# A change to a kernel

A Trainium2 kernel in Tile. Each change is traced through the code before it is run; then its result is given, and at the end why.

## The inputs

From the reference program:

~~~python
D_MODEL = 1024
BATCH = 1
SEQ = 512
DEPTH = 1
HEAD_DIM = 64
MOBA_HEADS = 8
MOBA_BLOCK = 256
MOBA_TOPK = 3
DSA_HEADS = 8
DSA_MAX_TOPK = 256
IDX_HEADS = 8
IDX_DIM = 64
N_GROUPS = 4
EXPERTS_PER_GROUP = 8
N_EXPERTS = N_GROUPS * EXPERTS_PER_GROUP
EXPERT_TOPK = 2
EXPERT_FF = 512
DISPATCH_BLOCK = 256
Q_CHUNK = 128
ROPE_THETA = 10000.0
RMS_EPS = 1e-6
NEG = -1e30
MOBA_WIDTH = MOBA_HEADS * HEAD_DIM
DSA_WIDTH = DSA_HEADS * HEAD_DIM
IDX_SCALE = (IDX_HEADS * IDX_DIM) ** -0.5
IN_SIZES = (MOBA_WIDTH,) * 3 + (DSA_WIDTH,) * 3 + (IDX_HEADS * IDX_DIM, IDX_DIM, IDX_HEADS, D_MODEL, D_MODEL)
IN_COLS = sum(IN_SIZES)
SPLIT_POINTS = tuple(int(v) for v in np.cumsum(IN_SIZES)[:-1])
kernel_name = "hybrid_moba_dsa_hier_moe_block"
_drawn_inputs = setup_inputs
def setup_inputs(seed: int = 0) -> dict:
    key = jax.random.key(seed)
    ks = jax.random.split(key, 16)
    nrm = jax.random.normal
    f32 = jnp.float32
    return {
        "x": nrm(ks[0], (BATCH, SEQ, D_MODEL), f32),
        "g_mix": 1.0 + 0.02 * nrm(ks[1], (DEPTH, D_MODEL), f32),
        "w_in": nrm(ks[2], (DEPTH, D_MODEL, IN_COLS), f32) * D_MODEL ** -0.5,
        "w_proj_a": nrm(ks[3], (DEPTH, MOBA_WIDTH, D_MODEL), f32) * MOBA_WIDTH ** -0.5,
        "w_proj_b": nrm(ks[4], (DEPTH, DSA_WIDTH, D_MODEL), f32) * DSA_WIDTH ** -0.5,
        "w_out": nrm(ks[5], (DEPTH, D_MODEL, D_MODEL), f32) * D_MODEL ** -0.5,
        "g_ffn": 1.0 + 0.02 * nrm(ks[6], (DEPTH, D_MODEL), f32),
        "w_group": nrm(ks[7], (DEPTH, D_MODEL, N_GROUPS), f32) * D_MODEL ** -0.5,
        "b_group": 0.01 * nrm(ks[8], (DEPTH, N_GROUPS), f32),
        "w_expert": nrm(ks[9], (DEPTH, D_MODEL, N_EXPERTS), f32) * D_MODEL ** -0.5,
        "b_expert": 0.01 * nrm(ks[10], (DEPTH, N_EXPERTS), f32),
        "w1": nrm(ks[11], (DEPTH, N_EXPERTS, D_MODEL, EXPERT_FF), f32) * D_MODEL ** -0.5,
        "w3": nrm(ks[12], (DEPTH, N_EXPERTS, D_MODEL, EXPERT_FF), f32) * D_MODEL ** -0.5,
        "w2": nrm(ks[13], (DEPTH, N_EXPERTS, EXPERT_FF, D_MODEL), f32) * EXPERT_FF ** -0.5,
        "g_final": 1.0 + 0.02 * nrm(ks[14], (D_MODEL,), f32),
    }
def setup_inputs(seed=0):
    import zlib
    import numpy as np
    out = dict(_drawn_inputs(seed))
    spreads = {}
    factors = {'g_mix': 2.706, 'b_group': 15.181, 'b_expert': 14.289, 'g_final': 8.255, 'g_ffn': 4.466}
    for name, (base, spread) in spreads.items():
        noise = np.random.default_rng([zlib.crc32(name.encode()), seed]).standard_normal(out[name].shape)
        drawn = base * np.exp(spread * noise) if base else spread * noise
        out[name] = __import__('jax').numpy.asarray(drawn.astype(out[name].dtype))
    for name, factor in factors.items():
        out[name] = (out[name] * factor).astype(out[name].dtype)
    return out
~~~

## The kernel

This version passes the check below. Parts that the changes do not touch are left out, as marked.

~~~python
import math
from contextlib import ExitStack
import numpy as np
import concourse.bass as bass
import concourse.tile as tile
from concourse import mybir
from concourse._compat import with_exitstack
F32 = mybir.dt.float32
F32R = mybir.dt.float32r
BF16 = mybir.dt.bfloat16
F16 = mybir.dt.float16
I32 = mybir.dt.int32
U32 = mybir.dt.uint32
AF = mybir.ActivationFunctionType
ALU = mybir.AluOpType
AX = mybir.AxisListType
PSUM = bass.MemoryType.PSUM
P = 128
T = 512
D = 1024
NT = T // P
NK = D // P
DH = 64
NH = 8
TOPK = 128
NE = 32
NG = 4
EPG = 8
NL = 40
FF = 512
CAP = 32
QE = 4
NQ = NE // QE
PIECES = 24
REST = 6
CW = 256
EPS = 1e-6
NEG = -1e30
DROP = -3e38
BIGPOS = 1048576.0
IDX_SCALE = (8 * 64) ** -0.5
H2 = 1024.0
C_COLS = {}
def _const_block():
    parts = []
    def put(name, a):
        first = sum(p.shape[1] for p in parts)
        C_COLS[name] = (first, a.shape[1])
        parts.append(a.astype(np.float32))
    p = np.arange(P)[:, None]
    c = np.arange(P)[None, :]
    put("ident", (p == c) * 1.0)
    put("ones", np.ones((P, P)))
    put("slot", np.broadcast_to(np.arange(CAP)[None, :] - BIGPOS, (P, CAP)))
    put("iota", np.broadcast_to(np.arange(NE)[None, :], (P, NE)))
    put("tri", (p < c) * 1.0)
    return np.concatenate(parts, 1)
def _rope_block():
    inv = np.power(np.float32(10000.0), -np.arange(0, DH, 2, dtype=np.float32) / np.float32(DH))
    ang = np.arange(T, dtype=np.float32)[None, :] * inv.astype(np.float32)[:, None]
    cs = np.tile(np.repeat(np.cos(ang), 2, 0), (2, 1))
    sn = np.tile(np.stack([np.sin(ang), -np.sin(ang)], 1).reshape(DH, T), (2, 1))
    mask = np.zeros((P, T), np.float32)
    mask[:, T - P:] = np.where(np.arange(P)[None, :] <= np.arange(P)[:, None], 0.0, NEG)
    return np.stack([cs, sn, mask], 1).astype(np.float32)
CONST = _const_block()
ROPE = _rope_block()
CHUNKS = ["qi0", "qi1", "va0", "va1", "qa0", "ka0", "qa1", "ka1", "vb0", "vb1", "qb0", "kb0", "qb1", "kb1",
          "ga0", "ga1", "ga2", "ga3", "gb0", "gb1", "gb2", "gb3"]
BASE = {"qa": 0, "ka": 512, "va": 1024, "qb": 1536, "kb": 2048, "vb": 2560, "qi": 3072, "ki": 3584, "wi": 3648,
        "ga": 3656, "gb": 4680}
PAIRS = np.arange(DH).reshape(2, DH // 2).T.reshape(-1)
def _chunk_cols(name):
    base, n = BASE[name[:2]], int(name[2:])
    if name[0] in "qk":
        return (base + DH * (4 * n + np.arange(4))[:, None] + PAIRS[None, :]).reshape(-1)
    return base + CW * n + np.arange(CW)
PRIO = 500
SHARE = {"a0": (9.1, 4.4), "a1": (10.2, 3.4), "b0": (15.8, 6.3), "b1": (5, 3.7)}
RATIO = 0.55
N_RAW = 3
N_SLOTS, N_LEFT, N_RIGHT = 14, 3, 5
class Slots:
    def __init__(self):
        self.idle, self.held, self.count = [], {}, 0
    def add(self, pool, n, prefix):
        self.idle += [(pool, f"{prefix}{i}") for i in range(n)]
    def get(self, shape, dtype, name):
        assert self.idle, name
        assert math.prod(shape[1:]) * mybir.dt.size(dtype) <= 8192, (name, shape)
        place = self.idle.pop(0)
        self.count += 1
        t = place[0].tile(shape, dtype, tag=place[1], name=f"{name}_{self.count}")
        self.held[id(t)] = (place, t)
        return t
    def free(self, *tiles):
        for t in tiles:
            self.idle.append(self.held.pop(id(t))[0])
@with_exitstack
def layer_kernel(ctx: ExitStack, tc: tile.TileContext, xT, x, w_ki, w_ch, w_ab, w_out, g_mix, g_ffnk, g_fin, w_r, b_r,
                 w_e, const, rope, out):
    nc = tc.nc
    pe, act, dve, pool, sp = nc.tensor, nc.scalar, nc.vector, nc.gpsimd, nc.sync
    cp = ctx.enter_context(tc.tile_pool(name="cp", bufs=1))
    sm = ctx.enter_context(tc.tile_pool(name="sm", bufs=2))
    big = ctx.enter_context(tc.tile_pool(name="big", bufs=1))
    pm = ctx.enter_context(tc.tile_pool(name="pm", bufs=3, space=PSUM))
    pa = ctx.enter_context(tc.tile_pool(name="pa", bufs=2, space=PSUM))
    pt_ = ctx.enter_context(tc.tile_pool(name="pt_", bufs=2, space=PSUM))
    pb = ctx.enter_context(tc.tile_pool(name="pb", bufs=1, space=PSUM))
    S = Slots()
    S.add(big, N_SLOTS, "s")
    first_half = ExitStack()
    wp, t2r = [first_half.enter_context(tc.tile_pool(name=n, bufs=1, side="right")) for n in ("wp", "t2r")]
    upto_heads = ExitStack()
    c1, t2p = [upto_heads.enter_context(tc.tile_pool(name=n, bufs=1)) for n in ("c1", "t2p")]
    temps = {"r": (t2r, 8), "e": (t2p, 4), "p": (t2p, 3)}
    def t2(shape, dtype=F32, name="t2", tag="r"):
        return temps[tag][0].tile(shape, dtype, tag=tag, name=name, bufs=temps[tag][1])
    def small(shape, name, dtype=F32):
        return sm.tile(shape, dtype, tag=name, name=name)
    def bank(name="mm"):
        return pm.tile([P, 512], F32, tag="mm", name=name)
    def split(hi, lo, raw, eng):
        act.copy(hi, raw)
        eng.tensor_tensor(lo, raw, hi.bitcast(F32), ALU.subtract)
    def halves_of(hi, lo, src, place=None, engs=(dve, pool)):
        n = hi.shape[2]
        for a in range(0, NK, 4):
            raw = wp.tile([P, 4, n], F32, tag="raw", name="raw", bufs=N_RAW) if place is None else place[:, a:a + 4]
            sp.dma_start(out=raw, in_=src[:, a:a + 4])
            split(hi[:, a:a + 4], lo[:, a:a + 4], raw, engs[a // 4])
            yield
    def w_pair(n=CW):
        return [wp.tile([P, NK, n], F32R, tag=name, name=name, bufs=2) for name in ("wh", "wl")]
    def load_split(src, pair=None, place=None, engs=(dve, pool)):
        hi, lo = pair or w_pair()
        for _ in halves_of(hi, lo, src, place, engs):
            pass
        return hi, lo
    def w_out_raw(n, raw):
        for a in range(0, NK, 4):
            sp.dma_start(out=raw[:, a:a + 4], in_=w_out[n, :, a:a + 4])
        return raw
    def w_out_split(raw):
        hi, lo = [S.get([P, NK, CW], F32R, h) for h in ("woh", "wol")]
        for a in range(0, NK, 4):
            split(hi[:, a:a + 4], lo[:, a:a + 4], raw[:, a:a + 4], pool if a else dve)
        return hi, lo
    xg = cp.tile([P, NK], F32, name="xg")
    sp.dma_start(out=xg, in_=g_mix)
    raws = [S.get([P, NK, n], F32, "raw") for n in (P, CW)]
    wki = w_pair(P)
    load_ki = halves_of(*wki, w_ki, raws[0])
    xraw = [S.get([P, 4, T], F32, "xraw") for _ in range(2)]
    xh = [S.get([P, 4, T], F32R, "xh") for _ in range(2)]
    xl = [S.get([P, 4, T], F32R, "xl") for _ in range(2)]
    w_q0 = w_pair()
    load_q0 = halves_of(*w_q0, w_ch[CHUNKS.index("qa0")], raws[1])
    for k in range(NK):
        if k % 4 == 0:
            next(load_ki)
        r, h, l = xraw[k // 4][:, k % 4], xh[k // 4][:, k % 4], xl[k // 4][:, k % 4]
        sp.dma_start(out=r, in_=xT[:, k])
        act.activation(h, r, AF.Copy, scale=xg[:, k:k + 1])
        dve.scalar_tensor_tensor(l, r, xg[:, k:k + 1], h.bitcast(F32), ALU.mult, ALU.subtract)
        if k % 4 == 3:
            next(load_q0)
    S.free(*xraw, *raws)
    w_k0 = load_split(w_ch[CHUNKS.index("ka0")])
    cb = cp.tile([P, C_COLS["tri"][0]], F32, name="cb")
    sp.dma_start(out=cb, in_=const[:, :cb.shape[1]])
    def cst(name):
        a, n = C_COLS[name]
        return cb[:, a:a + n]
    ident, ones = cst("ident"), cst("ones")
    rc = c1.tile([P, 3, T], F32, name="rc")
    cosr, sinr, cmask = rc[:, 0], rc[:, 1], rc[:, 2]
    rbc = t2r.tile([P, T], F32, tag="rbc", name="rbc", bufs=1)
    xtok = [S.get([P, 2, D], F32, "xtok") for _ in range(2)]
    ssq = cp.tile([P, NT], F32, name="ssq")
    rstd = cp.tile([P, NT], F32, name="rstd")
    half = cp.tile([P, NT], F32, name="half")
    dve.memset(half, -0.5)
    junk = S.get([P, 2, D], F32, "junk")
    for t in range(NT):
        xt = xtok[t // 2][:, t % 2]
        sp.dma_start(out=xt, in_=x[t * P:(t + 1) * P])
        act.activation(junk[:, t % 2], xt, AF.Square, accum_out=ssq[:, t:t + 1])
    sp.dma_start(out=rc, in_=rope)
    dve.tensor_scalar(rstd, ssq, 1.0 / D, EPS, ALU.mult, ALU.add)
    pool.tensor_tensor(rstd, rstd, half, ALU.pow)
    in_order = ExitStack()
    in_order.enter_context(tc.manual_schedule(engines={mybir.EngineType.PE}))
    def xk(k, part):
        return (xh if part == 0 else xl)[k // 4][:, k % 4]
    def proj_T(w, col, ps, ks=range(NK), t0=0):
        hi, lo = w
        for k in ks:
            a, xhi, xlo, o = hi[:, k, col:col + P], xk(k, 0)[:, t0:], xk(k, 1)[:, t0:], ps[:, t0:]
            pe.matmul(o, a, xhi, start=k == 0, stop=False)
            pe.matmul(o, a, xlo, start=False, stop=False)
            pe.matmul(o, lo[:, k, col:col + P], xhi, start=False, stop=k == NK - 1)
            yield 0.64 * (T - t0) / T
    done, due = set(), [0.0]
    def run(gen, cost=1e9):
        due[0] += cost
        while due[0] > 0:
            c = next(gen, None)
            if c is None:
                due[0] = 0.0
            elif isinstance(c, str):
                done.add(c)
            else:
                due[0] -= c
    def run_to(gen, mark):
        while mark not in done:
            run(gen, 0.3)
        due[0] = 0.0
    def rope_of(ps, rows=P, t0=0):
        u, r, ps = t2([rows, T], name="ru")[:, t0:], t2([rows, T], name="r"), ps[:, t0:]
        rv = r[:, t0:]
        dve.tensor_tensor(rv, ps, sinr[:rows, t0:], ALU.mult)
        dve.stream_shuffle(u, rv, [i ^ 1 for i in range(32)])
        dve.tensor_tensor(ps, ps, cosr[:rows, t0:], ALU.mult)
        dve.tensor_tensor(rv, ps, u, ALU.add)
        return r
    def chunk(name):
        with tc.high_priority(PRIO):
            return load_split(w_ch[CHUNKS.index(name)], engs=(pool, pool))
    def first_token(name):
        return P if name[:2] == "qi" else 0
    def two_blocks(name):
        w, ps = chunk(name), []
        for b in range(2):
            ps.append(bank())
            yield from proj_T(w, b * P, ps[b], t0=first_token(name))
        return ps
    LOW, UPP = slice(0, 64), slice(64, 128)
    def q_stack(name, ps):
        qs = Q[name[1:]] = S.get([P, 4, T], F32R, name)
        for b in range(2):
            t0 = first_token(name)
            r = rope_of(ps[b], t0=t0)
            for j, h, l in ((2 * b, LOW, UPP), (2 * b + 1, UPP, LOW)):
                act.copy(qs[h, j, t0:], r[h, t0:])
                pool.tensor_tensor(qs[l, j, t0:], r[h, t0:], qs[h, j, t0:].bitcast(F32), ALU.subtract)
    def k_stack(name, ps):
        ks, klo = K[name[1:]] = [S.get([P, 4, T], F32R, n + name) for n in ("hi", "lo")]
        for b in range(2):
            r = rope_of(ps[b])
            for j, h, l in ((2 * b, LOW, UPP), (2 * b + 1, UPP, LOW)):
                act.copy(ks[h, j], r[h])
                act.copy(ks[l, j], r[h])
                for o in (h, l):
                    pool.tensor_tensor(klo[o, j], r[h], ks[h, j].bitcast(F32), ALU.subtract)
    def qk(*names):
        for name in names:
            ps = yield from two_blocks(name)
            (q_stack if name[0] == "q" else k_stack)(name, ps)
# ... lines 261 to 274 left out
    Q, K, V = {}, {}, {}
    psk = pb.tile([P, 512], F32, tag="o", name="psk")
# ... lines 277 to 281 left out
    ps_k = [pa.tile([P, 512], F32, tag="sc", name="ps_k") for _ in range(2)]
    run(proj_T(w_k0, 0, ps_k[0]))
    rps = pt_.tile([P, 512], F32, tag="tr", name="rps")
# ... lines 285 to 303 left out
    wi = c1.tile([P, NT, NH], F32, name="wi")
    bias_b = {i: c1.tile([P, (i + 1) * P], F32, name=f"bias{i}") for i in range(1, NT)}
# ... lines 306 to 324 left out
    def topk(i):
        sc = bias_b[i]
        for _ in range(TOPK // 8):
            m8 = small([P, 8], "m8")
            dve.max(m8, sc)
            dve.match_replace(sc, m8, sc, DROP)
        dve.tensor_scalar(sc, sc, DROP / 2, NEG, ALU.is_gt, ALU.mult)
    oT = {}
    def causal(i):
        return cmask[:, T - (i + 1) * P:]
    def sparse(i):
        return cmask[:, T - P:] if i == 0 else bias_b[i]
    def attend(quad, work):
# ... lines 338 to 342 left out
        es, pts, ops = {}, {}, {}
        def scores(pr, i):
# ... lines 345 to 347 left out
            for s in range(2):
                j = 2 * pr + s
                ps = pa.tile([P, 512], F32, tag="sc", name="ps")
# ... lines 351 to 360 left out
        def transposes(pr, i):
            n = (i + 1) * P
            pts[pr, i] = []
            for e in es.pop((pr, i)):
                tr = pt_.tile([P, 512], F32, tag="tr", name="tr")
                for kt in range(i + 1):
                    pe.transpose(tr[:, kt * P:(kt + 1) * P], e[:, kt * P:(kt + 1) * P], ident)
                pt = t2([P, T], name="pt", tag="p")
                act.copy(pt[:, :n], tr[:, :n])
                pts[pr, i].append(pt)
        def values(pr, i):
            if i == 0:
                ops[pr] = pb.tile([P, 512], F32, tag="o", name="ops")
# ... lines 374 to 395 left out
    def gate(w, b):
        ps = bank()
        yield from proj_T(w, b * P, ps)
        g = t2([P, T], name="g")
        dve.tensor_tensor(g, ps, rbc, ALU.mult)
        act.activation(g, g, AF.Tanh, scale=0.5)
        return g
    def branch_w(br, n, tag="wl"):
        with tc.high_priority(PRIO):
            both = wp.tile([P, 2, 4, CW], F32R, tag=tag, name="wab", bufs=2)
            raw = wp.tile([P, 4, CW], F32, tag="raw", name="raw", bufs=N_RAW)
            sp.dma_start(out=raw, in_=w_ab[br, n])
            split(both[:, 0], both[:, 1], raw, dve)
        return both
    def branch_out(wo, br, b):
        oh, ol = oT[br]
        py = bank()
        for k in range(4):
            a = wo[:, 0, k, b * P:(b + 1) * P]
            pe.matmul(py, a, oh[:, k], start=k == 0, stop=False)
            pe.matmul(py, a, ol[:, k], start=False, stop=False)
            pe.matmul(py, wo[:, 1, k, b * P:(b + 1) * P], oh[:, k], start=False, stop=k == 3)
            yield 0.64
        return py
    ma = []
    def merge_a():
        for n in range(4):
            wg, wo, gs = chunk(f"ga{n}"), branch_w(0, n), []
            for b in range(2):
                gs.append((yield from gate(wg, b)))
            for b in range(2):
                c, g = 2 * n + b, gs[b]
                py = yield from branch_out(wo, "a", b)
                if not ma:
                    ma.extend(S.get([P, 4, T], F32, "ma") for _ in range(2))
                dve.scalar_tensor_tensor(ma[c // 4][:, c % 4], g, 1.0, py, ALU.add, ALU.mult)
    gb = []
    wbs = []
    def gates_b():
        for n in range(4):
            wg = chunk(f"gb{n}")
            for b in range(2):
                gb.append((yield from gate(wg, b)))
        wbs.extend(branch_w(1, n, "wl" if n < 2 else "wh") for n in range(4))
    def together(g1, g2, share):
        owed = 0.0
        for c in g1:
            yield c
            owed += share
            while owed >= 1:
                owed -= 1
                c = next(g2, None)
                if c is not None:
                    yield c
        yield from g2
    def pair_of_outputs():
        return S.get([P, 4, T], F32R, "oh"), S.get([P, 4, T], F32R, "ol")
    def others():
# ... lines 454 to 459 left out
        yield from merge_a()
        S.free(*oT["a"])
        yield from qk("qb1", "kb1")
        yield "b1"
# ... lines 464 to 470 left out
    attend("a1", work)
    S.free(V["a"])
    run_to(work, "b0")
    oT["b"] = pair_of_outputs()
    for i in range(1, NT):
        topk(i)
    attend("b0", work)
    x2 = []
    def x2t(t):
        return x2[t // 2][:, t % 2]
    for t in range(NT):
        if t % 2 == 0:
            x2.append(S.get([P, 2, D], F32, "x2"))
        sp.dma_start(out=x2t(t), in_=x[t * P:(t + 1) * P])
    run_to(work, "b1")
    attend("b1", work)
    run_to(work, "end")
    S.free(V["b"], *xh, *xl)
    upto_heads.close()
    S.add(ctx.enter_context(tc.tile_pool(name="more0", bufs=1, reuse_waits="tile")), N_LEFT, "m0")
    todo = [(q, i) for q in range(NQ) for i in range(PIECES)]
    gfn, have, kept = [], {}, [0]
    def fetch(n):
        for _ in range(n):
            if not todo or len(S.idle) <= kept[0]:
                return
            if todo[0] == (NQ - 1, PIECES - 4) and not gfn:
                gfn.append(S.get([P, D], F32, "gfn"))
                sp.dma_start(out=gfn[0], in_=g_fin)
                if not S.idle:
                    return
            q, i = todo.pop(0)
            have[q, i] = S.get([P, QE * FF], F32, "we")
            sp.dma_start(out=have[q, i], in_=w_e[q, i])
    def spend(q, i):
        S.free(have.pop((q, i)))
        fetch(1)
    mt = [S.get([P, 2, NK, P], F32R, "mt") for _ in range(NT)]
    ws = []
    raws = [w_out_raw(n, S.get([P, NK, CW], F32, "wraw")) for n in range(2)]
    br = cp.tile([P, NL], F32, name="br")
    gfk = cp.tile([P, NK], F32, name="gfk")
    gf8 = cp.tile([P, NK], F32, name="gf8")
    early = S.get([P, NK * NL + P], F32, "early")
    wr, tri = early[:, :NK * NL].rearrange("p (k c) -> p k c", k=NK), early[:, NK * NL:]
    for dst, src in ((br, b_r), (gfk, g_ffnk), (wr, w_r), (tri, const[:, C_COLS["tri"][0]:])):
        sp.dma_start(out=dst, in_=src)
    dve.tensor_scalar(gf8, gfk, 1.0 / H2, None, ALU.mult)
    for k in range(NK):
        dve.tensor_scalar(wr[:, k], wr[:, k], gf8[:, k:k + 1], None, ALU.mult)
    for n in range(4):
        wo = wbs[n]
        if n in (1, 2):
            raws.append(w_out_raw(n + 1, wp.tile([P, NK, CW], F32, tag="wl", name="wraw", bufs=2)))
        for b in range(2):
            c = 2 * n + b
            g, py = gb[c], None
            gen = branch_out(wo, "b", b)
            while py is None:
                try:
                    next(gen)
                except StopIteration as e:
                    py = e.value
            dve.scalar_tensor_tensor(py, g, 1.0, py, ALU.add, ALU.mult)
            dve.tensor_tensor(py, ma[c // 4][:, c % 4], py, ALU.add)
            if c in (0, 2):
                ws.append(w_out_split(raws[c // 2]))
                S.free(raws[c // 2])
            if c == 5:
                ws.append(w_out_split(raws[2]))
                fetch(len(S.idle))
            for t in range(NT):
                mv, h, l = py[:, t * P:(t + 1) * P], mt[t][:, 0, c], mt[t][:, 1, c]
                act.activation(h, mv, AF.Copy, scale=0.5)
                dve.scalar_tensor_tensor(l, mv, 0.5, h.bitcast(F32), ALU.mult, ALU.subtract)
    S.free(*oT["b"], *ma)
    ws.append(w_out_split(raws[3]))
    in_order.close()
    first_half.close()
    tb = ctx.enter_context(tc.tile_pool(name="tb", bufs=1, side="right", reuse_waits="tile"))
    temps.update({n: (tb, b) for n, b in (("sel", 1), ("selT", 1), ("hT", 2), ("xs", 1), ("y", 3))})
    S.add(ctx.enter_context(tc.tile_pool(name="more1", bufs=1, side="right", reuse_waits="tile")), N_RIGHT, "m1")
    ordered = ExitStack()
    ordered.enter_context(tc.manual_schedule(engines={mybir.EngineType.SP}))
    misc = t2([P, 4 * P], name="misc", tag="y")
    def x2_chunk(n, t, between={}):
        hi, lo = ws[n]
        ps = bank()[:, :CW]
        for k in range(NK):
            for f, *args in between.get(k, ()):
                f(*args)
            a = mt[t][:, 0, k]
            pe.matmul(ps, a, hi[:, k], start=k == 0, stop=False)
            pe.matmul(ps, a, lo[:, k], start=False, stop=False)
            pe.matmul(ps, mt[t][:, 1, k], hi[:, k], start=False, stop=k == NK - 1)
        o = x2t(t)[:, n * CW:(n + 1) * CW]
        dve.tensor_tensor(o, ps, o, ALU.add)
    E = {}
    G = cp.tile([P, NT, NE], F32, name="G")
    pos = cp.tile([P, NT, NE], F32, name="pos")
    ecum = cp.tile([P, 2, NE], F32, name="ecum")
    rs2 = cp.tile([P, NT], F32, name="rs2")
    iota = cst("iota")
    h2 = []
    lps = pb.tile([P, 512], F32, tag="o", name="lps")
    ssp, pre = cp.tile([P, NT, 4], F32, name="ssp"), cp.tile([P, NT], F32, name="pre")
    zero = t2([P, NT * NL], name="zero", tag="hT")
    dve.memset(zero, 0.0)
    pe.matmul(lps[:, :NT * NL], ident, zero, start=True, stop=False, skip_group_check=True)
    seq = [(n, t) for n in range(2) for t in range(NT)] + [(n, t) for t in range(NT) for n in (2, 3)]
    xts = {}
    def turn(n, t):
        xc = x2t(t)[:, n * CW:(n + 1) * CW]
        tr = pa.tile([P, 512], F32, tag="sc", name="xtr")
        for k in range(2):
            pe.transpose(tr[:, k * P:(k + 1) * P], xc[:, k * P:(k + 1) * P], ident)
        a = 2 * P * (seq.index((n, t)) % 2)
        xs = xts[n, t] = misc[:, a:a + 2 * P].rearrange("p (k q) -> p k q", k=2)
        act.copy(xs, tr[:, :CW].rearrange("p (k q) -> p k q", k=2))
        junk = t2([P, CW], name="junk", tag="hT")
        act.activation(junk, xc, AF.Square, accum_out=ssp[:, t, n:n + 1])
        if n == 2:
            dve.tensor_reduce(pre[:, t:t + 1], ssp[:, t, 0:3], AX.X, ALU.add)
            dve.tensor_scalar(pre[:, t:t + 1], pre[:, t:t + 1], 1.0 / (D * H2 * H2), EPS / (H2 * H2), ALU.mult, ALU.add)
        if n == 3:
            r = rs2[:, t:t + 1]
            dve.scalar_tensor_tensor(r, ssp[:, t, 3:4], 1.0 / (D * H2 * H2), pre[:, t:t + 1], ALU.mult, ALU.add)
            pool.tensor_tensor(r, r, half[:, 0:1], ALU.pow)
    def logits(n, t):
        xs = xts.pop((n, t))
        for k in range(2):
            pe.matmul(lps[:, t * NL:(t + 1) * NL], xs[:, k], wr[:, 2 * n + k], start=False, stop=n + k == 4,
                      skip_group_check=True)
    routes = {}
    def route(t):
        lg = small([P, NL], "lg")
        dve.scalar_tensor_tensor(lg, lps[:, t * NL:(t + 1) * NL], rs2[:, t:t + 1], br, ALU.mult, ALU.add)
        gv, gi = small([P, 8], "gv"), small([P, 8], "gi", U32)
        dve.max(gv, lg[:, :8])
        dve.max_index(gi, gv, lg[:, :8])
        pen = small([P, NG], "pen")
        dve.tensor_scalar(pen, iota[:, :NG], gi[:, 0:1], NEG, ALU.not_equal, ALU.mult)
        el = lg[:, 8:]
        eg = el.rearrange("p (g e) -> p g e", g=NG)
        dve.tensor_tensor(eg, eg, pen.unsqueeze(2).to_broadcast([P, NG, EPG]), ALU.add)
        ev_, ei = small([P, 8], "ev"), small([P, 8], "ei", U32)
        dve.max(ev_, el)
        dve.max_index(ei, ev_, el)
        o1 = small([P, NE], "o1")
        dve.tensor_scalar(o1, iota, ei[:, 0:1], None, ALU.is_equal)
        E[t] = sm.tile([P, NE], F32, tag=f"E{t % 2}", name="E", bufs=1)
        dve.scalar_tensor_tensor(E[t], iota, ei[:, 1:2], o1, ALU.is_equal, ALU.add)
        routes[t] = lg, gv, ev_, ei, o1
    def place(t):
        pps = pt_.tile([P, 512], F32, tag="tr", name="pps")
        pe.matmul(pps[:, :NE], tri, E[t], start=True, stop=t % 2 == 0)
        if t % 2:
            pe.matmul(pps[:, :NE], ones, E[t - 1], start=False, stop=True)
        dve.scalar_tensor_tensor(pos[:, t], E[t], -BIGPOS, pps[:, :NE], ALU.mult, ALU.add)
        one_hot(sel[:, t:t + 1], 0, t, 1)
        if t % 2:
            dve.tensor_tensor(ecum[:, t // 2], E[t - 1], E[t], ALU.add)
# ... lines 633 to 636 left out
        act.activation(d4, d4, AF.Exp, accum_out=gs)
# ... lines 638 to 648 left out
    def h2_parts(t):
        hv = x2t(t).rearrange("p (k q) -> p k q", k=NK)
        ho, lo = [h2[t // 2][:, t % 2, part] for part in range(2)]
        for a in (0, 4):
            q, r = slice(a, a + 4), rs2[:, t:t + 1]
            act.activation(ho[:, q], hv[:, q], AF.Copy, scale=r)
            if a and t >= NT - 2:
                dve.scalar_tensor_tensor(lo[:, q], hv[:, q], r, ho[:, q], ALU.mult, ALU.subtract)
            else:
                f = t2([P, 4, P], name="f", tag="selT")
                act.activation(f, hv[:, q], AF.Copy, scale=r)
                pool.tensor_tensor(lo[:, q], f, ho[:, q], ALU.subtract)
    fetch(len(S.idle))
    slot = cst("slot")
    def one_hot(dst, e, t0, nt, pos=pos):
        dve.tensor_tensor(dst, slot.unsqueeze(1).unsqueeze(1).to_broadcast([P, nt, QE, CAP]),
                          pos[:, t0:t0 + nt, e:e + QE].unsqueeze(3).to_broadcast([P, nt, QE, CAP]), ALU.is_equal)
    def gather_block(ps, sel, t, ks):
        sv = sel[:, t].rearrange("p e s -> p (e s)")
        for b, k in enumerate(ks):
            o = ps[:, b * P:(b + 1) * P]
            pe.matmul(o, h2[t // 2][:, t % 2, 0, k], sv, start=t % 2 + b == 0, stop=False, skip_group_check=True)
            pe.matmul(o, h2[t // 2][:, t % 2, 1, k], sv, start=False, stop=t % 2 == 1, skip_group_check=True)
    def scale_out(xs, ps, h, a):
        dve.tensor_tensor(xs[:, a:a + 4, h], ps.rearrange("p (k s) -> p k s", k=4),
                          gf8[:, a:a + 4].unsqueeze(2).to_broadcast([P, 4, P]), ALU.mult)
    def gather(xs, sel, h, a):
        ps = bank("gps")
        for t in (2 * h, 2 * h + 1):
            gather_block(ps, sel, t, range(a, a + 4))
        scale_out(xs, ps, h, a)
    sel = t2([P, NT, QE, CAP], F16, name="sel", tag="sel")
    for n, t in seq:
# ... lines 682 to 689 left out
        if n < 2 and t == NT - 1:
            S.free(*ws[n])
            fetch(2 - n)
        if n == 3:
            S.free(mt[t])
            if t % 2 == 0:
                fetch(1)
        if (n, t) not in seq[-2:]:
            turn(n, t)
            logits(n, t)
# ... lines 700 to 704 left out
        if n == 2 and t == NT - 1:
            S.free(*ws[2])
            fetch(2)
    S.free(*ws[3])
    xs = t2([P, NK, 2, P], name="xs", tag="xs")
    def up(m, k, hs, ps, xs, w):
        for h in hs:
            for e in range(QE):
                pe.matmul(ps[h][CAP * e:CAP * (e + 1)], xs[:, k, h, CAP * e:CAP * (e + 1)], w[:, e * FF:(e + 1) * FF],
                          start=k == 0, stop=k == NK - 1)
    def down(k, ys, hT, w):
        for h in range(2):
            for e in range(QE):
                pe.matmul(ys[h][CAP * e:CAP * (e + 1)], hT[h][:, k, CAP * e:CAP * (e + 1)], w[:, e * FF:(e + 1) * FF],
                          start=k == 0, stop=k == 3)
    def two(pool_, tag, name):
        return [pool_.tile([P, 512], F32, tag=tag, name=name) for _ in range(2)]
    def transposed(gsel):
        tr = bank("gtr")
        for t in range(NT):
            pe.transpose(tr[:, t * P:(t + 1) * P], gsel[:, t], ident)
        selT = t2([P, T], F32R, name="selT", tag="selT")
        gate = small([P, 2], "gate")
        dve.tensor_scalar(selT, tr, 0.0, None, ALU.not_equal)
        dve.tensor_reduce(gate, tr.rearrange("p (h t) -> p h t", h=2), AX.X, ALU.max)
        return selT, gate
    def gated(sel, G):
        gsel = t2([P, NT, QE, CAP], name="gsel", tag="hT")
        for a in range(2):
            dve.tensor_tensor(gsel[:, 2 * a:2 * a + 2], sel[:, 2 * a:2 * a + 2],
                              G[:, 2 * a:2 * a + 2].unsqueeze(3).to_broadcast([P, 2, QE, CAP]), ALU.mult)
        return transposed(gsel.rearrange("p t e s -> p t (e s)"))
    def silu_of(h1):
        both = t2([P, 2, FF], name="silu", tag="y")
        out = [both[:, h] for h in range(2)]
        for h in range(2):
            act.activation(out[h], h1[h], AF.Silu)
        return out
    def hidden(a, h3, gate):
        for h in range(2):
            dve.scalar_tensor_tensor(a[h], a[h], gate[:, h:h + 1], h3[h], ALU.mult, ALU.mult)
    def hidden_T(a, h):
        tr = bank("htr")
        for k in range(4):
            pe.transpose(tr[:, k * P:(k + 1) * P], a[h][:, k * P:(k + 1) * P], ident)
        hT = t2([P, 4, P], name="hT", tag="hT")
        act.copy(hT, tr.rearrange("p (k s) -> p k s", k=4))
        return hT
    def parts_of(ys):
        out = []
        for h in range(2):
            y = t2([P, 2, 512], F32R, name="y", tag="y")
            split(y[:, 0], y[:, 1], ys[h], dve)
            out.append(y)
        return out
    def combine(selT, y, c, t):
        ps = bank("cps")
        sl = selT[:, t * P:(t + 1) * P]
        pe.matmul(ps, sl, y[t // 2][:, 0], start=True, stop=False)
        pe.matmul(ps, sl, y[t // 2][:, 1], start=False, stop=True)
        o = x2t(t)[:, c * 512:(c + 1) * 512]
        dve.tensor_tensor(o, ps, o, ALU.add)
    def rest_of_tokens():
        own = t2([P, 1024], name="own", tag="y")
        n = NT * NE
        pe_, ge_, tmp = [own[:, a * n:(a + 1) * n].rearrange("p (t e) -> p t e", t=NT) for a in range(3)]
        sel = own[:, 3 * n:3 * n + NT * P // 2].bitcast(F16).rearrange("p (t e s) -> p t e s", t=NT, e=QE)
        xs = S.get([P, NK, 2, P], F32, "xsr")
        dve.tensor_copy(pe_, pos)
        dve.tensor_copy(ge_, G)
        with tc.For_i(0, NQ, 1) as qv:
            def weights(i):
                w = S.get([P, QE * FF], F32, "wf")
                sp.dma_start(out=w, in_=w_e[bass.ds(qv, 1), i].rearrange("q p c -> p (q c)"))
                return w
            for r in range(1, 2 * P // CAP):
                dve.tensor_scalar(pe_[:, :, :QE], pe_[:, :, :QE], float(CAP), None, ALU.subtract)
                one_hot(sel, 0, 0, NT, pe_)
                for h in range(2):
                    for a in (0, 4):
                        gather(xs, sel, h, a)
                selT, gate = gated(sel, ge_[:, :, :QE])
                hs = []
                for m in range(2):
                    hs.append(two(pa, "sc", "h1") if m == 0 else two(pt_, "tr", "h3"))
                    for k in range(NK):
                        w = weights(NK * m + k)
                        up(m, k, range(2), hs[m], xs, w)
                        S.free(w)
                a = silu_of(hs[0])
                hidden(a, hs[1], gate)
                hT = [hidden_T(a, h) for h in range(2)]
                for c in range(2):
                    ys = two(pa, "sc", "y0") if c == 0 else two(pt_, "tr", "y1")
                    for k in range(4):
                        w = weights(2 * NK + 4 * c + k)
                        down(k, ys, hT, w)
                        S.free(w)
                    y = parts_of(ys)
                    for t in range(NT):
                        combine(selT, y, c, t)
            for v in (pe_, ge_):
                dve.tensor_copy(tmp[:, :, :NE - QE], v[:, :, QE:])
                dve.tensor_copy(v[:, :, :NE - QE], tmp[:, :, :NE - QE])
        S.free(xs)
    def use(q, i, f, *args):
        f(*args, have[q, i])
        spend(q, i)
    for a in (0, 4):
# ... lines 814 to 816 left out
    route(NT - 1)
    h1 = two(pa, "sc", "h1")
    for k in range(NK):
        up(0, k, (0,), h1, xs, have[0, k])
        if k == 5:
            h2_parts(NT - 1)
            place(NT - 1)
            S.free(early)
    for a in (0, 4):
        gather(xs, sel, 1, a)
    in_order.close()
    gates(NT - 1)
    fetch(len(S.idle))
    cps = pt_.tile([P, 512], F32, tag="tr", name="cps")
    pe.matmul(cps[:, :2 * NE], ones, ecum.rearrange("p h e -> p (h e)"), start=True, stop=True)
    cmax = cp.tile([P, 1], F32, name="cmax")
    dve.tensor_reduce(cmax, cps[:, :2 * NE], AX.X, ALU.max)
    cint = cp.tile([P, 1], I32, name="cint")
    dve.tensor_copy(cint, cmax)
    last = NQ - 1
    in_order.enter_context(tc.manual_schedule(engines={mybir.EngineType.PE}))
    waiting = []
    for q in range(NQ):
        if q == REST:
            for f in waiting:
                f()
            waiting = []
            in_order.close()
            ordered.close()
            rv = nc.values_load(cint[0:1, 0:1], min_val=0, max_val=T)
            with tc.If(rv > CAP):
                rest_of_tokens()
            ordered.enter_context(tc.manual_schedule(engines={mybir.EngineType.SP}))
            in_order.enter_context(tc.manual_schedule(engines={mybir.EngineType.PE}))
            kept[0] = 0
            fetch(len(S.idle))
        if q > 0:
            h1 = two(pa, "sc", "h1")
        for k in range(NK):
            use(q, k, up, 0, k, (1,) if q == 0 else range(2), h1, xs)
            if k and waiting:
                waiting.pop(0)()
        for f in waiting:
            f()
        a = silu_of(h1)
        selT, gate = gated(sel, G[:, :, QE * q:QE * (q + 1)])
        h3 = two(pt_, "tr", "h3")
        for k in range(NK):
            use(q, NK + k, up, 1, k, range(2), h3, xs)
        hidden(a, h3, gate)
        if q < last:
            sel = t2([P, NT, QE, CAP], F16, name="sel", tag="sel")
            for t in range(0, NT, 2):
                one_hot(sel[:, t:t + 2], QE * (q + 1), t, 2)
            xs = t2([P, NK, 2, P], name="xs", tag="xs")
            for b in (0, 4):
                gather(xs, sel, 0, b)
        hT = [hidden_T(a, h) for h in range(2)]
        if q < last:
            for b in (0, 4):
                gather(xs, sel, 1, b)
        if q == REST - 1:
            kept[0] = NK
        ys = two(pa, "sc", "y0")
        for k in range(4):
            use(q, 2 * NK + k, down, k, ys, hT)
        y = parts_of(ys)
        if q == last:
            break
        ys = two(pt_, "tr", "y1")
        for k in range(4):
            use(q, 2 * NK + 4 + k, down, k, ys, hT)
            if k:
                combine(selT, y, 0, k - 1)
        combine(selT, y, 0, NT - 1)
        y = parts_of(ys)
        waiting = [lambda t=t, y=y, selT=selT: combine(selT, y, 1, t) for t in range(NT)]
    in_order.close()
    ordered.close()
    fo = [S.get([P, D], F32, "fo") for _ in range(NT)]
    def squares(t, c):
        junk = t2([P, 512], name="junk", tag="hT")
        act.activation(junk, x2t(t)[:, c * 512:(c + 1) * 512], AF.Square, scale=D ** -0.5, accum_out=ssp[:, t, c:c + 1])
    def first_half(t):
        combine(selT, y, 0, t)
        squares(t, 0)
        dve.tensor_scalar(ssp[:, t, 0:1], ssp[:, t, 0:1], EPS, None, ALU.add)
        pool.tensor_tensor(fo[t][:, :512], x2t(t)[:, :512], gfn[0][:, :512], ALU.mult)
    ys = two(pt_, "tr", "y1")
    for k in range(4):
        use(q, 2 * NK + 4 + k, down, k, ys, hT)
        first_half(k)
    y = parts_of(ys)
    for t in range(NT):
        combine(selT, y, 1, t)
        squares(t, 1)
        r = small([P, 1], "fin")
        pool.tensor_tensor(r, ssp[:, t, 1:2], ssp[:, t, 0:1], ALU.add)
        pool.tensor_tensor(r, r, half[:, 0:1], ALU.pow)
        act.activation(fo[t][:, :512], fo[t][:, :512], AF.Copy, scale=r)
        sp.dma_start(out=out[t * P:(t + 1) * P, :512], in_=fo[t][:, :512])
        dve.scalar_tensor_tensor(fo[t][:, 512:], x2t(t)[:, 512:], r, gfn[0][:, 512:], ALU.mult, ALU.mult)
        sp.dma_start(out=out[t * P:(t + 1) * P, 512:], in_=fo[t][:, 512:])
def host_layout(inputs):
    f = {k: np.asarray(v) for k, v in inputs.items()}
    w_in = f["w_in"][0]
    def pk(a, nk):
        return np.ascontiguousarray(a.reshape(nk, P, -1).transpose(1, 0, 2))
    ki = np.zeros((D, P), np.float32)
    ki[:, :DH] = w_in[:, BASE["ki"] + PAIRS]
    ki[:, DH:DH + NH] = w_in[:, BASE["wi"]:BASE["wi"] + NH]
    w_e = np.empty((NQ, PIECES, P, QE, FF), np.float32)
    for m, n in enumerate(("w1", "w3")):
        w_e[:, NK * m:NK * (m + 1)] = f[n][0].reshape(NQ, QE, NK, P, FF).transpose(0, 2, 3, 1, 4)
    w_e[:, 2 * NK:] = f["w2"][0].reshape(NQ, QE, 4, P, 2, 512).transpose(0, 4, 2, 3, 1, 5).reshape(NQ, NK, P, QE, FF)
    ab = np.stack([np.stack([pk(f[n][0][:, c * CW:(c + 1) * CW], 4) for c in range(4)]) for n in ("w_proj_a", "w_proj_b")])
    return {
        "xT": pk(f["x"][0].T, NK), "x": f["x"][0], "w_ki": pk(ki, NK),
        "w_ch": np.stack([pk(w_in[:, _chunk_cols(n)], NK) for n in CHUNKS]),
        "w_ab": ab, "w_out": np.stack([pk(f["w_out"][0][:, c * CW:(c + 1) * CW], NK) for c in range(4)]),
        "g_mix": np.ascontiguousarray(f["g_mix"][0].reshape(NK, P).T),
        "g_ffnk": np.ascontiguousarray(f["g_ffn"][0].reshape(NK, P).T),
        "g_fin": np.broadcast_to(f["g_final"], (P, D)).copy(),
        "w_r": pk(np.concatenate([f["w_group"][0], np.zeros((D, 4), np.float32), f["w_expert"][0]], 1), NK),
        "b_r": np.broadcast_to(np.concatenate([f["b_group"][0], np.full(4, NEG, np.float32), f["b_expert"][0]]),
                               (P, NL)).copy(),
        "w_e": w_e.reshape(NQ, PIECES, P, QE * FF), "const": CONST, "rope": ROPE,
    }
ORDER = ["xT", "x", "w_ki", "w_ch", "w_ab", "w_out", "g_mix", "g_ffnk", "g_fin", "w_r", "b_r", "w_e", "const",
         "rope"]
def kernel(**inputs):
    import concourse.bacc as _bacc
    import concourse.tile as _tile
    from concourse import mybir as _mybir
    from concourse.bass_utils import run_bass_kernel_spmd as _run
    nc = _bacc.Bacc("TRN2", target_bir_lowering=False, num_devices=1)
    laid = host_layout(inputs)
    arrays, args = {}, []
    for name in ORDER:
        a = laid[name]
        arrays[f"in_{name}_dram"] = a
        args.append(nc.dram_tensor(f"in_{name}_dram", a.shape, _mybir.dt.from_np(a.dtype), kind="ExternalInput").ap())
    args.append(nc.dram_tensor("out_0_dram", (T, D), F32, kind="ExternalOutput").ap())
    with _tile.TileContext(nc, schedule_with_timeline_sim=True) as tc:
        layer_kernel(tc, *args)
    r = _run(nc, [arrays], core_ids=[0])
    return r.results[0]["out_0_dram"].reshape(1, T, D)
~~~

## The check

Each version is built for the chip and then run in the instruction-level simulator with its race detector on. The run must end, and the outputs must be finite and agree with the reference within bounds. A version can fail by a data race, a semaphore race, a deadlock, NaN or inf, wrong values, a read of memory that it has not written, or a refusal by the build. The simulator fills memory that was never written with NaN and refuses most reads of bytes that still belong to an earlier tile. Tile gives a tile its slot at its first write; tiles of one tag take their slots in the order in which the code first writes them, while other ready work may be reordered; a deadlock over slots is found when the kernel is built.

## Change 1, to the kernel above

~~~diff
--- before.py
+++ after.py
@@ -32,7 +32,6 @@
 QE = 4
 NQ = NE // QE
 PIECES = 24
-REST = 6
 CW = 256
 EPS = 1e-6
 NEG = -1e30
@@ -142,10 +141,10 @@
         for a in range(0, NK, 4):
             sp.dma_start(out=raw[:, a:a + 4], in_=w_out[n, :, a:a + 4])
         return raw
-    def w_out_split(raw):
+    def w_out_split(raw, eng):
         hi, lo = [S.get([P, NK, CW], F32R, h) for h in ("woh", "wol")]
         for a in range(0, NK, 4):
-            split(hi[:, a:a + 4], lo[:, a:a + 4], raw[:, a:a + 4], pool if a else dve)
+            split(hi[:, a:a + 4], lo[:, a:a + 4], raw[:, a:a + 4], eng)
         return hi, lo
     xg = cp.tile([P, NK], F32, name="xg")
     sp.dma_start(out=xg, in_=g_mix)
@@ -489,10 +488,10 @@
     upto_heads.close()
     S.add(ctx.enter_context(tc.tile_pool(name="more0", bufs=1, reuse_waits="tile")), N_LEFT, "m0")
     todo = [(q, i) for q in range(NQ) for i in range(PIECES)]
-    gfn, have, kept = [], {}, [0]
+    gfn, have = [], {}
     def fetch(n):
         for _ in range(n):
-            if not todo or len(S.idle) <= kept[0]:
+            if not todo or not S.idle:
                 return
             if todo[0] == (NQ - 1, PIECES - 4) and not gfn:
                 gfn.append(S.get([P, D], F32, "gfn"))
@@ -516,8 +515,6 @@
     for dst, src in ((br, b_r), (gfk, g_ffnk), (wr, w_r), (tri, const[:, C_COLS["tri"][0]:])):
         sp.dma_start(out=dst, in_=src)
     dve.tensor_scalar(gf8, gfk, 1.0 / H2, None, ALU.mult)
-    for k in range(NK):
-        dve.tensor_scalar(wr[:, k], wr[:, k], gf8[:, k:k + 1], None, ALU.mult)
     for n in range(4):
         wo = wbs[n]
         if n in (1, 2):
@@ -533,18 +530,20 @@
                     py = e.value
             dve.scalar_tensor_tensor(py, g, 1.0, py, ALU.add, ALU.mult)
             dve.tensor_tensor(py, ma[c // 4][:, c % 4], py, ALU.add)
-            if c in (0, 2):
-                ws.append(w_out_split(raws[c // 2]))
-                S.free(raws[c // 2])
-            if c == 5:
-                ws.append(w_out_split(raws[2]))
-                fetch(len(S.idle))
             for t in range(NT):
                 mv, h, l = py[:, t * P:(t + 1) * P], mt[t][:, 0, c], mt[t][:, 1, c]
                 act.activation(h, mv, AF.Copy, scale=0.5)
                 dve.scalar_tensor_tensor(l, mv, 0.5, h.bitcast(F32), ALU.mult, ALU.subtract)
+            if c == 0:
+                pool.tensor_tensor(wr, wr, gf8.unsqueeze(2).to_broadcast([P, NK, NL]), ALU.mult)
+            if c in (1, 3):
+                ws.append(w_out_split(raws[c // 2], pool))
+                S.free(raws[c // 2])
+            if c == 5:
+                ws.append(w_out_split(raws[2], pool))
+                fetch(len(S.idle))
     S.free(*oT["b"], *ma)
-    ws.append(w_out_split(raws[3]))
+    ws.append(w_out_split(raws[3], dve))
     in_order.close()
     first_half.close()
     tb = ctx.enter_context(tc.tile_pool(name="tb", bufs=1, side="right", reuse_waits="tile"))
@@ -764,6 +763,9 @@
         pe.matmul(ps, sl, y[t // 2][:, 1], start=False, stop=True)
         o = x2t(t)[:, c * 512:(c + 1) * 512]
         dve.tensor_tensor(o, ps, o, ALU.add)
+    def with_x(ps, t):
+        pe.matmul(ps, ident, x2t(t)[:, 512:], start=True, stop=False, skip_group_check=True)
+        return ps
     def rest_of_tokens():
         own = t2([P, 1024], name="own", tag="y")
         n = NT * NE
@@ -837,19 +839,6 @@
     in_order.enter_context(tc.manual_schedule(engines={mybir.EngineType.PE}))
     waiting = []
     for q in range(NQ):
-        if q == REST:
-            for f in waiting:
-                f()
-            waiting = []
-            in_order.close()
-            ordered.close()
-            rv = nc.values_load(cint[0:1, 0:1], min_val=0, max_val=T)
-            with tc.If(rv > CAP):
-                rest_of_tokens()
-            ordered.enter_context(tc.manual_schedule(engines={mybir.EngineType.SP}))
-            in_order.enter_context(tc.manual_schedule(engines={mybir.EngineType.PE}))
-            kept[0] = 0
-            fetch(len(S.idle))
         if q > 0:
             h1 = two(pa, "sc", "h1")
         for k in range(NK):
@@ -864,6 +853,8 @@
         for k in range(NK):
             use(q, NK + k, up, 1, k, range(2), h3, xs)
         hidden(a, h3, gate)
+        if q == last:
+            total = {t: with_x(p.tile([P, 512], F32, tag=tag, name="fin"), t) for t, p, tag in ((3, pb, "o"), (2, pm, "mm"))}
         if q < last:
             sel = t2([P, NT, QE, CAP], F16, name="sel", tag="sel")
             for t in range(0, NT, 2):
@@ -875,8 +866,6 @@
         if q < last:
             for b in (0, 4):
                 gather(xs, sel, 1, b)
-        if q == REST - 1:
-            kept[0] = NK
         ys = two(pa, "sc", "y0")
         for k in range(4):
             use(q, 2 * NK + k, down, k, ys, hT)
@@ -893,30 +882,47 @@
         waiting = [lambda t=t, y=y, selT=selT: combine(selT, y, 1, t) for t in range(NT)]
     in_order.close()
     ordered.close()
+    for t in range(2):
+        total[t] = with_x(pa.tile([P, 512], F32, tag="sc", name="fin"), t)
     fo = [S.get([P, D], F32, "fo") for _ in range(NT)]
-    def squares(t, c):
-        junk = t2([P, 512], name="junk", tag="hT")
-        act.activation(junk, x2t(t)[:, c * 512:(c + 1) * 512], AF.Square, scale=D ** -0.5, accum_out=ssp[:, t, c:c + 1])
+    def square(t, c, v, eng):
+        junk, o = t2([P, 512], name="junk", tag="hT"), ssp[:, t, c:c + 1]
+        if eng is act:
+            act.activation(junk, v, AF.Square, scale=D ** -0.5, accum_out=o)
+        else:
+            dve.tensor_tensor_reduce(junk, v, v, 1.0 / D, 0.0, ALU.mult, ALU.add, o)
+        if c == 0:
+            dve.tensor_scalar(o, o, EPS, None, ALU.add)
     def first_half(t):
-        combine(selT, y, 0, t)
-        squares(t, 0)
-        dve.tensor_scalar(ssp[:, t, 0:1], ssp[:, t, 0:1], EPS, None, ALU.add)
+        square(t, 0, x2t(t)[:, :512], act)
         pool.tensor_tensor(fo[t][:, :512], x2t(t)[:, :512], gfn[0][:, :512], ALU.mult)
+    def second_half(t, v, eng):
+        square(t, 1, v, eng)
+        r = small([P, 1], "fin")
+        pool.tensor_scalar(r, ssp[:, t, 1:2], ssp[:, t, 0:1], -0.5, ALU.add, ALU.pow)
+        act.activation(fo[t][:, :512], fo[t][:, :512], AF.Copy, scale=r)
+        sp.dma_start(out=out[t * P:(t + 1) * P, :512], in_=fo[t][:, :512])
+        dve.scalar_tensor_tensor(fo[t][:, 512:], v, r, gfn[0][:, 512:], ALU.mult, ALU.mult)
+        sp.dma_start(out=out[t * P:(t + 1) * P, 512:], in_=fo[t][:, 512:])
     ys = two(pt_, "tr", "y1")
     for k in range(4):
         use(q, 2 * NK + 4 + k, down, k, ys, hT)
+        combine(selT, y, 0, k)
         first_half(k)
     y = parts_of(ys)
     for t in range(NT):
-        combine(selT, y, 1, t)
-        squares(t, 1)
-        r = small([P, 1], "fin")
-        pool.tensor_tensor(r, ssp[:, t, 1:2], ssp[:, t, 0:1], ALU.add)
-        pool.tensor_tensor(r, r, half[:, 0:1], ALU.pow)
-        act.activation(fo[t][:, :512], fo[t][:, :512], AF.Copy, scale=r)
-        sp.dma_start(out=out[t * P:(t + 1) * P, :512], in_=fo[t][:, :512])
-        dve.scalar_tensor_tensor(fo[t][:, 512:], x2t(t)[:, 512:], r, gfn[0][:, 512:], ALU.mult, ALU.mult)
-        sp.dma_start(out=out[t * P:(t + 1) * P, 512:], in_=fo[t][:, 512:])
+        sl = selT[:, t * P:(t + 1) * P]
+        for part in range(2):
+            pe.matmul(total[t], sl, y[t // 2][:, part], start=False, stop=part == 1, skip_group_check=True)
+        second_half(t, total[t], dve if t % 2 else act)
+    rv = nc.values_load(cint[0:1, 0:1], min_val=0, max_val=T)
+    with tc.If(rv > CAP):
+        for t in range(NT):
+            dve.tensor_copy(x2t(t)[:, 512:], total[t])
+        rest_of_tokens()
+        for t in range(NT):
+            first_half(t)
+            second_half(t, x2t(t)[:, 512:], act)
 def host_layout(inputs):
     f = {k: np.asarray(v) for k, v in inputs.items()}
     w_in = f["w_in"][0]
~~~

### Trace

1. The hunks in order.
 - `REST` is removed.
 - `w_out_split` takes one engine.
 - `kept` leaves `fetch`.
 - The eight VectorE scalings of `wr` become one GpSimd multiply after c == 0.
 - The w_out splits move to c 1, 3 and 5 on GpSimd, with the last on VectorE.
 - `with_x` starts a PSUM group with ident times the residual.
 - The `tc.If` block leaves q == 6.
 - `total[3]` takes the one bank of `pb` "o", and `total[2]` takes one of three "mm" banks.
 - `total[0]` and `total[1]` take the two "sc" banks.
 - `square` and `second_half` may read PSUM, and one branch is `dve.tensor_tensor_reduce`.
 - The tail accumulates into `total`, and the conditional fallback comes after the stores.

2. Slots for the w_out splits: can a `S.get` find no place? After `upto_heads.close()` there are 14 + 3 = 17. The printed holders are x2 2, ma 2, oT["b"] 2, mt 4, raws 2 and early 1, which is 13, so 4 are idle if nothing unseen is held. c=1 takes 2 and frees 1 (3 left). c=3 takes 2 and frees 1 (2 left). c=5 takes 2 (0 left), and `fetch(0)` does nothing. The old c=0, 2, 5 gave the same counts. `raws[2]` exists at c=5 because n=1 appended it. `S.free(*oT["b"], *ma)` returns 4 before the last split.

3. `wr` scaling. `gf8` is written on VectorE before the loop. `wr` comes by DMA into `early`. The GpSimd multiply has both inputs in SBUF, [128, 8, 40] against a broadcast of [128, 8, 1], and its output is in place. Its first reader is `logits`, later in the code, so Tile supplies the wait. It multiplies by the same factors as before, once each. Nothing is lost here.

4. Splits on GpSimd: `split` does `act.copy(hi, raw)` and then `eng.tensor_tensor(lo, raw, hi.bitcast(F32), ALU.subtract)`. All of these are SBUF tiles, so the rule that GpSimd cannot access PSUM is not touched.

5. Which waits went with the removed If? It closed and reopened the PE and SP manual orders and flushed `waiting`. Without it, q=6 runs `waiting.pop(0)()` for k=1 to 4, which gives all four c=1 combines of q=5. q=7 does the same for those of q=6. The list is therefore empty when `for f in waiting` is reached. No combine is dropped.

6. Does `with_x` read a finished residual? At q=7 it stands after `hidden`, past those four combines. `x2t(t)[:, 512:]` then holds the contributions of q=0 to 6. The c=1 part of q=7 is added only by `pe.matmul(total[t], sl, y[t // 2][:, part], start=False, ...)`. Each part enters once. `x2t` second halves are not changed between there and the tail.

7. Banks. Can `total[2]`, held in "mm", stop the ring? `hidden_T` and `combine` need one "mm" bank at a time and two remain, from a free pool. `pb` "o" last held `lps`, whose last reader is `route(NT - 1)`, before the q loop. `total[0]` and `total[1]` are first written after `parts_of(ys)` has read both "sc" banks of y0. `ys` of y1 uses the two "tr" banks, whose earlier h3 was read by `hidden`. No cycle appears.

8. Accumulation bits. `start=True` in `with_x` clears and sets the whole 512-column bank over four quadrants, and nothing else writes those banks before the two `start=False` matmuls. These add onto the residual. This is the PE-borne seed that the Trainium skill's PSUM page accepts, not an engine-written one. The opening line is `pe.matmul(ps, ident, x2t(t)[:, 512:], start=True, ...)`.

9. The tail, t=0: `second_half(0, total[0], act)`. The Square activation reads one PSUM input, writes junk to SBUF and accumulates into `ssp[:, 0, 1:2]`. `pool.tensor_scalar(r, ssp1, ssp0, -0.5, ALU.add, ALU.pow)` has SBUF operands only, and gives (s1 + s0 + EPS) to the power -0.5 with EPS from `if c == 0`. The final `dve.scalar_tensor_tensor(fo[t][:, 512:], v, r, gfn...)` reads one tensor from PSUM and one from SBUF. That is legal.

10. The tail, t=1: `second_half(1, total[1], dve)` calls `square(1, 1, v, dve)`, which issues `dve.tensor_tensor_reduce(junk, v, v, 1.0 / D, 0.0, ALU.mult, ALU.add, o)`. Are both tensor inputs in SBUF? `v` is `total[1]`, a `pa` tile in PSUM, and it is passed as both tensors. The Trainium skill's PSUM page says that a VectorE instruction may take at most one tensor input from PSUM, and that a second one is read as zeros without an error. Being the same address does not exempt it: the exceptions are pointer scalars and the match-value pairs. t=3 repeats it with `total[3]` in `pb`. No line copies `v` to SBUF first.

11. What follows if it reached the chip: the product is x times 0, so `ssp[:, 1, 1:2]` is 0. Then r comes from the first half's sum alone, about 1.41 times too large, for token tiles 1 and 3. That would be finite but wrong. A build that enforces the operand rule stops earlier. The printed VectorE lines that take a PSUM tensor and a second tensor input all pair one with SBUF (`ps` with `sinr`, `py` with `g`, `h3[h]` with `a[h]`), so none shows two being accepted.

12. The fallback at the end. The copies of `total[t]` into `x2t` restore complete second halves, and then `rest_of_tokens` adds to both halves. `first_half` and `second_half` recompute `fo` and store again. In that second use every `square` gets `act` and an SBUF operand. By then the slots hold x2 2, fo 4, gfn 1 and probably h2, out of 22, so "xsr" and "wf" fit. The "sc" banks return once the copies have read them. The "y" tag has 3 buffers: `own` plus two. The second stores to `out` follow the first through the recomputed `fo` tiles, whose rewrite waits for the earlier DMA to read; completion of the earlier store rests on Tile's tracking. The mean load is 256·2/32 = 16 against `CAP` = 32, so the branch is unlikely to run.

13. Weighing. Slots, banks, residual counts and group bits all close. The one rule broken on every schedule is the two-PSUM-input reduction at t=1 and t=3. It is met when the instruction is built, if the operand rule is checked there. Otherwise it appears as wrong scales in half the tokens, or goes unnoticed by a simulator that reads both inputs. The forecast is a refusal by the build over that operand pair, with wrong values as the next possibility.

Verdict before the run: the build refuses it (chance of passing: 30 in 100).

### Result

The version was refused by the build.

~~~text
AssertionError: tensor_scalar on nc.gpsimd: op0=add and op1=pow must each be one of bypass, add, subtract, mult, max, min, is_equal, is_gt, is_ge, is_le, is_lt, the Pool engine's TENSOR_SCALAR op set (neuron-cc: NCC_IXCG966 "Instruction engine check failed (Pool)"; a bit-vector op pair is a Vector-engine-only form there, NCC_IBIR766). not_equal and the bit-vector ops run on nc.vector.tensor_scalar; divide, pow, mod and abs_max on neither engine's tensor_scalar
  line 967, in kernel: layer_kernel(tc, *args)
  line 917, in layer_kernel: second_half(t, total[t], dve if t % 2 else act)
  line 902, in second_half: pool.tensor_scalar(r, ssp[:, t, 1:2], ssp[:, t, 0:1], -0.5, ALU.add, ALU.pow)
~~~

## Trying a fix

The message refuses `tensor_scalar` on `nc.gpsimd` with op0=add and op1=pow: pow is outside that engine's op set for the instruction. The line the change set off is `pool.tensor_scalar(r, ssp[:, t, 1:2], ssp[:, t, 0:1], -0.5, ALU.add, ALU.pow)` in `second_half`, first reached at t=0; step 9 checked its operands but not its ops. VectorE's `tensor_scalar` is refused pow too, so the sum and power go back to the two `pool.tensor_tensor` instructions that passed before, with `half` as exponent. The other printed pow lines already have that form. The stop at t=0 hid step 10's fault at t=1 and t=3: `tensor_tensor_reduce` takes `v` from PSUM twice. A scaled copy in SBUF can be one factor, still on VectorE.

~~~diff
--- before.py
+++ after.py
@@ -891,5 +891,7 @@
             act.activation(junk, v, AF.Square, scale=D ** -0.5, accum_out=o)
         else:
-            dve.tensor_tensor_reduce(junk, v, v, 1.0 / D, 0.0, ALU.mult, ALU.add, o)
+            dve.tensor_scalar(junk, v, 1.0 / D, None, ALU.mult)
+            dve.tensor_tensor(junk, junk, v, ALU.mult)
+            dve.tensor_reduce(o, junk, AX.X, ALU.add)
         if c == 0:
             dve.tensor_scalar(o, o, EPS, None, ALU.add)
@@ -900,5 +902,6 @@
         square(t, 1, v, eng)
         r = small([P, 1], "fin")
-        pool.tensor_scalar(r, ssp[:, t, 1:2], ssp[:, t, 0:1], -0.5, ALU.add, ALU.pow)
+        pool.tensor_tensor(r, ssp[:, t, 1:2], ssp[:, t, 0:1], ALU.add)
+        pool.tensor_tensor(r, r, half[:, 0:1], ALU.pow)
         act.activation(fo[t][:, :512], fo[t][:, :512], AF.Copy, scale=r)
         sp.dma_start(out=out[t * P:(t + 1) * P, :512], in_=fo[t][:, :512])
~~~

Both replacements use instruction forms that the passing version prints. The power is taken of the same sum, and each VectorE multiply has at most one PSUM input; its sum is of v·v/D, as on ScalarE. No tile or slot is added. The remaining risk is the moved fallback: slots whose last use falls inside the `tc.If`, where `rest_of_tokens` reuses the "sc" banks within a loop, could meet a deadlock or a refusal. That weighs moderately against passing. Chance of passing: 72 in 100.

The patched version deadlocked.

~~~text
DeadlockException: Deadlock detected!
Tile gps_7896 (needed by I-7882, BassTileLoopBlock from kernel.py::777) is waiting for a slot of tag 'mm' of pool 'pm' (bufs=3); only 1 of that tag's slots is held (by fin_7673), but this control-flow block can't start until as many are free as its body uses.
If the tiles on a line above must be live at the same time, raise bufs= for their tag or give some of them another tag.
  line 969, in kernel: with _tile.TileContext(nc, schedule_with_timeline_sim=True) as tc:
~~~

### A second try, on top of the first

The first fault is gone: the build now gets past `second_half`, and another fault that it hid shows. Tile gps_7896, needed by a loop block, waits for an "mm" slot of `pm`; one of 3 is held, by fin_7673, which is `total[2]`. The loop in `rest_of_tokens` cannot start until its body's slots are free. The line the change set off is `dve.tensor_copy(x2t(t)[:, 512:], total[t])` inside `tc.If`. It is the last use of tiles written outside, so their release likely waits for the If to end, and the If waits for its loop. `total[0]` and `total[1]` would likewise hold both "sc" slots. Every `total` must have its last use before the `tc.If`. All eight PSUM banks are allotted, so more `bufs` is no cure.

~~~diff
--- before.py
+++ after.py
@@ -919,8 +919,8 @@
             pe.matmul(total[t], sl, y[t // 2][:, part], start=False, stop=part == 1, skip_group_check=True)
         second_half(t, total[t], dve if t % 2 else act)
+    for t in range(NT):
+        dve.tensor_copy(x2t(t)[:, 512:], total[t])
     rv = nc.values_load(cint[0:1, 0:1], min_val=0, max_val=T)
     with tc.If(rv > CAP):
-        for t in range(NT):
-            dve.tensor_copy(x2t(t)[:, 512:], total[t])
         rest_of_tokens()
         for t in range(NT):
~~~

With the copies ahead of the block, nothing inside it touches a `total` tile, so the three "mm" and both "sc" slots can be released before it starts. The copies run in both cases and write only residual halves that `with_x` has already read; the second halves stored before the `tc.If` come from `total`. Remaining risks are another tag held across the block, such as a big slot shared with `fo`, and the second stores to `out`. Neither shows a fault in the printed lines. Chance of passing: 80 in 100.

The patched version passed the check.

The run confirms that the build accepts the `pool.tensor_tensor` pair and that the deadlock goes once the copies precede the `tc.If`. No run tested the three-instruction VectorE reduction alone, nor whether the build refuses two PSUM inputs, and the patched version was not run on a chip. The second try's "Every `total` must have its last use before the `tc.If`" is too strict: `total[3]` holds the `pb` "o" bank, a tag that `rest_of_tokens` does not use, and `total[3]` did not need its copy moved for that loop. The result also does not say whether the branch inside the `tc.If` ran, so it does not show that the fallback's values are right. The patch cures the fault. It gives up the fused power, the fused reduction and copies made only when the fallback runs.

## Why change 1 failed

GpSimd's `tensor_scalar` has its own set of ALU ops, and `pow` is not in it, a rule that comes from the build's message. Before the change, `pow` stood in a `pool.tensor_tensor` with -0.5 read from the tile `half`, a form that the build accepts on GpSimd.

The second fault has another rule: a control-flow block that does not use the tiles holding a tag's slots starts only when as many slots of that tag are free as its body uses. Before the change, every combine went through a short-lived bank, `waiting` was flushed ahead of the `tc.If`, and no PSUM tile written outside was read inside it.

On a chip. The build refuses this version, so no program exists and nothing reaches a chip.

On a chip. The build refuses this version, so no program exists and nothing reaches a chip.

The trace in hindsight. The forecast was right: the build refused the version. The reason given was wrong, since it named step 10's reduction, which the build never reached. Step 9 quoted the refused line and checked its operands and its value, but not whether GpSimd's `tensor_scalar` takes `pow`. Step 13's "The one rule broken on every schedule is the two-PSUM-input reduction at t=1 and t=3" is false, because the `pow` rule is broken too, and earlier, at t=0. Step 10's suspicion has the Trainium skill's PSUM page behind it, but how the build treats that pair was not run; the patched version lacks it.

Step 7's "No cycle appears" and step 12's account of banks that "return once the copies have read them" missed the deadlock. Step 12 looked at the copies inside the `tc.If` and did not ask which slots the loop in `rest_of_tokens` needs before it can start. Step 13's "Slots, banks, residual counts and group bits all close" is therefore false for the banks.

To carry over. When a change puts an ALU op into another instruction form, as when it fuses two instructions into one, check the op against the set allowed for that form on that engine, besides the memory of its operands; here `pow` was accepted in a Pool tensor_tensor and refused in tensor_scalar. When a change moves a control-flow block or keeps tiles live across its start, check, for it and for each block inside it, that the tiles written before it that it does not itself use leave free as many slots of each tag as its body uses, apart from the slots that tiles it uses already hold.
